# A change to a kernel

A Trainium2 kernel in raw Bass. Each change is traced through the code before it is run; then its result is given, and at the end why.

## The inputs

From the reference program:

~~~python
D_MODEL = 1024
BATCH = 1
SEQ = 256
DEPTH = 2
GRID_W = 64
ROPE_THETA = 10000.0
Q_BLOCK = 128
EPS = 1e-6
PLE_DIM = 256
MLA_HEADS = 8
MLA_Q_LORA = 256
MLA_KV_LORA = 128
MLA_NOPE = 64
MLA_ROPE = 32
MLA_V = 64
GLA_HEADS = 4
GLA_DK = 64
GLA_DV = 128
GLA_GATE_RANK = 16
GLA_GATE_NORM = 16.0
GLA_CHUNK = 64
GQA_HEADS = 16
GQA_KV_HEADS = 4
GQA_HEAD_DIM = 64
N_EXPERTS = 16
EC_CAPACITY_FACTOR = 2
EXPERT_FF = 1024
D_MIX = MLA_HEADS * MLA_V + GLA_HEADS * GLA_DV
EVEN_SPLITS = (MLA_Q_LORA, MLA_KV_LORA, MLA_ROPE,
               GLA_HEADS * GLA_DK, GLA_HEADS * GLA_DK, GLA_HEADS * GLA_DV,
               2 * GLA_GATE_RANK, GLA_HEADS * GLA_DV)
ODD_SPLITS = (GQA_HEADS * GQA_HEAD_DIM, GQA_KV_HEADS * GQA_HEAD_DIM, GQA_KV_HEADS * GQA_HEAD_DIM)
N_EVEN = (DEPTH + 1) // 2
N_ODD = DEPTH // 2
DEEPNORM_ALPHA = (2.0 * DEPTH) ** 0.25
DEEPNORM_BETA = (8.0 * DEPTH) ** -0.25
HEAD_DIM = 64
RET_HEADS = (3 * D_MODEL // 8) // HEAD_DIM
RET_CHUNK = 256
MOBA_TOPK = 3
def setup_inputs(seed=0):
    out = dict(first_inputs(seed))
    for name, value in second_inputs(seed + 1).items():
        if name != "x":
            out[name + "_2"] = value
    return out
def setup_inputs(seed=0):
    import zlib
    import numpy as np
    out = dict(_drawn_inputs(seed))
    spreads = {}
    factors = {'mla_q_norm': 8.0,
     'mla_kv_norm': 8.0,
     'gla_gate_w_fwd': 3.378,
     'gla_gate_b_fwd': 6.922,
     'gla_gate_w_bwd': 3.218,
     'gla_gate_b_bwd': 6.989,
     'gla_norm': 8.0,
     'gqa_q_norm': 8.0,
     'gqa_k_norm': 8.0,
     'ple_gate_b': 8.0,
     'ffn1_norm_2': 3.975,
     'conv_b_2': 2.946,
     'conv_ln_g_2': 28.35,
     'conv_ln_b_2': 26.001,
     'ffn2_norm_2': 5.069,
     'final_norm_2': 7.46,
     'mix_norm_2': 3.729}
    for name, (base, spread) in spreads.items():
        noise = np.random.default_rng([zlib.crc32(name.encode()), seed]).standard_normal(out[name].shape)
        drawn = base * np.exp(spread * noise) if base else spread * noise
        out[name] = __import__('jax').numpy.asarray(drawn.astype(out[name].dtype))
    for name, factor in factors.items():
        out[name] = (out[name] * factor).astype(out[name].dtype)
    return out
~~~

## The kernel

This version passes the check below. Parts that the changes do not touch are left out, as marked.

~~~python
import concourse.bass as bass
import concourse.mybir as mybir
import numpy as np
from concourse.alu_op_type import AluOpType as ALU
F32 = mybir.dt.float32
BF16 = mybir.dt.bfloat16
I32 = mybir.dt.int32
F32R = mybir.dt.float32r
ACT = mybir.ActivationFunctionType
AX = mybir.AxisListType.X
P = 128
SEQ = 256
TILES = SEQ // P
D = 1024
DC = D // P
DEPTH = 2
EPS = 1e-6
ALPHA = (2.0 * DEPTH) ** 0.25
BANK = 512
Q_LORA, KV_LORA, ROPE_A = 256, 128, 32
MLA_HEADS, NOPE, V_DIM = 8, 64, 64
MLA_QK = NOPE + ROPE_A
GLA_HEADS, DK, DV, RANK, CHUNK = 4, 64, 128, 16, 64
N_CHUNKS = SEQ // CHUNK
GLA_WIDTH = GLA_HEADS * DK
GATE_NORM = 16.0
# ... lines 27 to 35 left out
GQA_HEADS, KV_HEADS, HD = 16, 4, 64
# ... lines 37 to 41 left out
RET_HEADS, MOBA_HEADS, CONV_W, KERNEL = 6, 6, 256, 31
RW, MW = RET_HEADS * HD, MOBA_HEADS * HD
# ... lines 44 to 81 left out
        self.sem = nc.alloc_semaphore(name)
        self.base = 0
    def at(self, n):
        return self.base + n
    def advance(self, n):
        self.base += n
class Chain:
    def __init__(self, nc, name):
        self.sem = nc.alloc_semaphore(name)
# ... lines 91 to 103 left out
    def add(self, loads, index, n_loads=1):
# ... lines 105 to 108 left out
    def take(self, n):
        self.taken += n
        return self.taken - n
# ... lines 112 to 114 left out
        for dst, src in self.units[u][0](self.slot(u), index):
            sp.dma_start(dst, src).then_inc(self.arrived[u % WEIGHT_SLOTS], 16)
    def issue(self, sp):
        for u in range(self.issued, min(self.taken + WEIGHT_SLOTS, len(self.units))):
            if u >= WEIGHT_SLOTS:
                sp.wait_ge(self.used, u - WEIGHT_SLOTS + 1)
            self.load(sp, u, self.units[u][1])
            self.issued = u + 1
# ... lines 123 to 169 left out
    for layer in range(DEPTH):
# ... lines 171 to 179 left out
    for layer in range(DEPTH):
# ... lines 181 to 184 left out
def build_program(nc, t, out):
# ... lines 186 to 194 left out
    ln_params = sb("ln_params", 2, D)
    ident = sb("ident", P)
    chunk_masks = sb("chunk_masks", 4, P)
    rope_mla = sb("rope_mla", TILES, 2, ROPE_A // 2)
# ... lines 199 to 204 left out
    norm_cols = sb("norm_cols", DC)
    routers = sb("routers", DEPTH, DC, EXPERTS)
    stat = sb("stat", 128)
# ... lines 208 to 213 left out
    x_hi, x_lo = over("x_hi", "x_cols", 0, DC, SEQ), over("x_lo", "mix_cols", 0, DC, SEQ)
# ... lines 215 to 227 left out
    ps = nc.alloc_psum_tensor("psum", [P, 8, BANK], F32)
    signals = {}
    def signal(name):
        if name not in signals:
            signals[name] = Signal(nc, name)
        return signals[name]
    dve_chain, act_chain, pool_chain = (Chain(nc, n) for n in ("dve_chain", "act_chain", "pool_chain"))
    stream = WeightStream(nc, ring)
# ... lines 236 to 240 left out
    class Arena:
        def __init__(self, at=0):
            self.at = at
        def take(self, *dims):
            n = int(np.prod(dims))
            assert self.at + n <= arena_size, (self.at, n)
            flat = arena[:, self.at:self.at + n]
            self.at += n
            if len(dims) == 1:
                return flat
            names = "abcd"[:len(dims)]
            spec = f"p ({' '.join(names)}) -> p {' '.join(names)}"
            return flat.rearrange(spec, **dict(zip(names[1:], dims[1:])))
    def load_params(sp, *pairs):
        for dst, src in pairs:
            sp.dma_start(dst, src, allow_slow_non_contiguous=True).then_inc(params.sem, 16)
# ... lines 257 to 259 left out
    def params_ready(engine):
        engine.wait_ge(params.sem, params_count[0])
    def spread(row):
        return row.partition_broadcast(P) if len(row.shape) == 1 else row.broadcast_to([P, row.shape[-1]])
    with nc.Block() as block:
        @block.sync
# ... lines 266 to 271 stand in the diff
                (rope_mla[:, :, :, :], t["c_rope_mla"].rearrange("(a p) k f -> p a k f", p=P)),
                (rope_gqa[:, :, :, :], t["c_rope_gqa"].rearrange("(a p) k f -> p a k f", p=P)),
# ... lines 274 to 280 stand in the diff
        @block.gpsimd
        def _(pool):
# ... lines 283 to 298 stand in the diff
            if gain is not None:
                params_ready(act)
            for b in range(DC // 2):
                act.wait_ge(turned.sem, turned.at(b + 1))
                if gain is None:
                    last = act.copy(high[:, 2 * b:2 * b + 2, :], ps[:, b, :].rearrange("p (c q) -> p c q", c=2))
                else:
                    for c in (2 * b, 2 * b + 1):
                        last = act.activation(high[:, c, :], ps[:, b, c % 2 * SEQ:c % 2 * SEQ + SEQ], ACT.Copy,
                                              scale=gain[:, c:c + 1])
                last.then_inc(kept.sem, 1)
        def keep_low(dve):
            for b in range(DC // 2):
# ... lines 312 to 314 left out
                if gain is None:
                    dve.tensor_tensor(low[:, both, :], bank, high[:, both, :].bitcast(F32), ALU.subtract)
                else:
                    for c in (2 * b, 2 * b + 1):
                        dve.scalar_tensor_tensor(out=low[:, c, :], in0=ps[:, b, c % 2 * SEQ:c % 2 * SEQ + SEQ],
# ... lines 320 to 324 left out
    def to_columns(src, high, low, ahead, first_params=(), more_params=()):
        turn, keep_high, keep_low = column_steps(src, high, low)
        with nc.Block() as block:
            @block.sync
            def _(sp):
                load_params(sp, *first_params)
                stream.issue(sp)
                load_params(sp, *more_params)
            @block.tensor
            def _(pe):
                turn(pe)
            @block.scalar
            def _(act):
                keep_high(act)
                ahead.first_high(act)
            @block.vector
            def _(dve):
                keep_low(dve)
                ahead.first_low(dve)
        close_columns()
    class PartedProducts:
        def __init__(self, first, n, x_high, x_low, banks, parts=w_parts, freed=None,
                     x_made=None):
# ... lines 348 to 358 left out
        def part_high(self, act, i, half):
# ... lines 360 to 362 left out
            if k >= 2:
                act.wait_ge(self.done.sem, self.done.at(k - 1))
            src = self.raw(i, half)
            act.copy(self.w_hi[:, half, 0:src.shape[-1]], src).then_inc(self.high.sem, 1)
        def part_low(self, dve, i, half):
            src = self.raw(i, half)
            dve.wait_ge(self.high.sem, self.high.at(2 * i + half + 1))
            dve.tensor_tensor(self.w_lo[:, half, 0:src.shape[-1]], src, self.w_hi[:, half, 0:src.shape[-1]].bitcast(F32),
                              ALU.subtract).then_inc(self.low.sem if half == 0 else stream.used, 1)
# ... lines 372 to 375 left out
        def products(self, pe, i, only=None):
            width = self.width(i)
            for half in (range(2) if only is None else (only,)):
                high, low = (w[:, half, 0:DC // 2 * width].rearrange("p (c n) -> p c n", c=DC // 2) for w in
                             (self.w_hi, self.w_lo))
                for w_part, x_parts in ((high, (self.x_high, self.x_low)), (low, (self.x_high,))):
                    if w_part is high:
                        pe.wait_ge(self.high.sem, self.high.at(2 * i + half + 1))
                        if self.x_made is not None and i == 0:
                            pe.wait_ge(self.x_made.sem, self.x_made.at(half + 1))
                    elif half == 0:
                        pe.wait_ge(self.low.sem, self.low.at(i + 1))
# ... lines 388 to 400 left out
                last.then_inc(self.done.sem, 1)
        def wait(self, engine, i):
            engine.wait_ge(self.done.sem, self.done.at(2 * i + 2))
# ... lines 404 to 406 left out
        return PartedProducts(stream.taken, n, x_hi, x_lo, banks, freed=signal("projection_kept"))
    def project(job, dst, leading=0, extra=None, activated=None):
# ... lines 409 to 414 left out
            def _(sp):
                stream.issue(sp)
            @block.tensor
            def _(pe):
                for k in range(2 * units):
                    job.products(pe, k // 2, k % 2)
                    extra.get("tensor", nothing)(pe, k)
# ... lines 422 to 443 left out
            def _(dve):
                for k in range(2 * units):
                    if k > 1:
                        job.part_low(dve, k // 2, k % 2)
                    extra.get("vector", nothing)(dve, k)
            if "gpsimd" in extra:
                @block.gpsimd
                def _(pool):
                    extra["gpsimd"](pool)
        job.close()
        freed.advance(units * TILES)
    def inverse_root(pool, dst, sums, count):
        n = dst.shape[-1]
        pool_chain.link(pool, pool.tensor_scalar(dst, sums, 1.0 / count, EPS, ALU.mult, ALU.add))
        return pool.tensor_tensor(dst, dst, half_power[:, 0:n], ALU.pow)
    def rotate(engine, first, second, cos, sin, scratch, chain=dve_chain):
# ... lines 460 to 463 left out
        chain.link(engine, engine.tensor_tensor(sc, second, cos, ALU.mult))
        engine.tensor_tensor(first, fc, ss, ALU.subtract)
# ... lines 466 to 472 stand in the diff
        dve.wait_ge(wanted.sem, wanted.at(1))
        dve.wait_ge(got.sem, got.at(1))
        dve_chain.link(dve, dve.tensor_scalar(y[:, 0, :], y[:, 0, :], stats[:, 0, 12:13], stats[:, 0, 14:15],
                                              ALU.subtract, ALU.mult))
        for a in range(TILES):
# ... lines 478 to 484 stand in the diff
        pool_chain.link(pool, pool.tensor_scalar(root, stats[:, :, 13:14], 1.0, EPS, ALU.mult, ALU.add))
        pool_chain.link(pool, pool.tensor_tensor(root, root, half_power[:, 0:TILES].rearrange(
            "p (a u) -> p a u", u=1), ALU.pow))
        pool_chain.link(pool, pool.tensor_tensor(stats[:, :, 15:16], root, stats[:, :, 12:13], ALU.mult))
        pool.tensor_scalar(stats[:, :, 15:16], stats[:, :, 15:16], -1.0, None, ALU.mult).then_inc(got.sem, 1)
    def layer_norm_centre(act, y, stats, got, centred):
        act.wait_ge(got.sem, got.at(1))
        act.activation(y[:, 1, :], y[:, 1, :], ACT.Identity, scale=stats[:, 1, 14:15],
                       bias=stats[:, 1, 15:16]).then_inc(centred.sem, 1)
    def mix_products(job):
# ... lines 495 to 497 left out
        def dve_side(dve):
            for k in range(4):
                if k < 2:
                    chunks = slice(4 * k, 4 * k + 4)
                    dve_chain.link(dve, dve.tensor_copy(x_hi[:, chunks, :], mix_cols[:, chunks, :]))
                    dve.tensor_tensor(mix_lo[:, chunks, :], mix_cols[:, chunks, :], x_hi[:, chunks, :].bitcast(F32),
                                      ALU.subtract).then_inc(job.x_made.sem, 1)
                job.part_low(dve, k // 2, k % 2)
        return act_side, dve_side
    def mix_out_norm():
        wanted, got, centred = (signal(s) for s in ("root_wanted", "root_ready", "tile_centred"))
        job = PartedProducts(stream.take(2), D, x_hi, mix_lo, range(4), x_made=signal("mix_parts_made"))
        act_side, dve_side = mix_products(job)
        y = Arena().take(TILES, D)
        stats = stat[:, 0:32].rearrange("p (a k) -> p a k", a=TILES)
        with nc.Block() as block:
            @block.sync
            def _(sp):
                stream.issue(sp)
            @block.tensor
            def _(pe):
                job.products(pe, 0), job.products(pe, 1)
            @block.scalar
            def _(act):
                act_side(act)
                layer_norm_centre(act, y, stats, got, centred)
            @block.vector
            def _(dve):
                dve_side(dve)
                params_ready(dve)
                for h in range(2):
                    job.wait(dve, h)
                    cols = slice(h * BANK, (h + 1) * BANK)
# ... lines 531 to 539 left out
            def _(pool):
                layer_norm_root(pool, stats, wanted, got)
        job.close()
        job.x_made.advance(2), wanted.advance(1), got.advance(1), centred.advance(1)
    def attention(heads, q_of, k_of, v_of, mix_head, scale, masked, mem, beside=None):
# ... lines 545 to 548 left out
        scores, norm, turned, kept, summed, stored = (signal(s) for s in (
# ... lines 550 to 556 left out
        with nc.Block() as block:
            @block.sync
            def _(sp):
                stream.issue(sp)
            @block.tensor
            def _(pe):
# ... lines 563 to 569 left out
                def turn(h):
# ... lines 571 to 578 left out
                def sum_values(h):
                    pe.wait_ge(kept.sem, kept.at(h + 1))
                    if h >= 4:
                        pe.wait_ge(stored.sem, stored.at(h // 2 - 1))
# ... lines 583 to 669 left out
                def _(pool):
                    beside.gpsimd(pool)
# ... lines 672 to 675 left out
    def even_mixer():
# ... lines 677 to 681 left out
        job = projection(EVEN_IN)
        to_columns(x, x_hi, x_lo, job, more_params=load)
# ... lines 684 to 700 left out
        sums = stat[:, 0:4]
        roots = stat[:, 4:8]
        unit = stream.take(1)
        squared, rooted, scaled, turned, taken, ready, kept, k_made, qk_made, freed = (signal(s) for s in (
# ... lines 705 to 709 left out
        with nc.Block() as block:
            @block.sync
            def _(sp):
                sp.wait_ge(cleared.sem, cleared.at(1))
                load_params(sp, (gate_w[0:RANK, 0:GLA_WIDTH], t["gla_gate_w_fwd"][0]),
                            (gate_w[RANK:2 * RANK, GLA_WIDTH:], t["gla_gate_w_bwd"][0]),
                            (gate_w[2 * RANK:2 * RANK + 1, 0:GLA_WIDTH], t["gla_gate_b_fwd"]),
                            (gate_w[2 * RANK:2 * RANK + 1, GLA_WIDTH:], t["gla_gate_b_bwd"]),
                            (gla_gain, spread(t["gla_norm"][0])))
                stream.issue(sp)
            @block.scalar
            def _(act):
                for a in range(TILES):
                    act.activation(latent[:, a, 0:Q_LORA], h[:, a, O_CQ:O_CQ + Q_LORA], ACT.Square,
                                   accum_out=sums[:, a:a + 1])
                    last = act.activation(latent[:, a, Q_LORA:], h[:, a, O_CKV:O_CKV + KV_LORA], ACT.Square,
                                          accum_out=sums[:, 2 + a:3 + a])
                last.then_inc(squared.sem, 1)
                act.wait_ge(rooted.sem, rooted.at(1))
                act.wait_ge(squared.sem, squared.at(1))
                for a in range(TILES):
                    act.activation(latent[:, a, 0:Q_LORA], h[:, a, O_CQ:O_CQ + Q_LORA], ACT.Copy,
                                   scale=roots[:, a:a + 1])
                    last = act.activation(latent[:, a, Q_LORA:], h[:, a, O_CKV:O_CKV + KV_LORA], ACT.Copy,
                                          scale=roots[:, 2 + a:3 + a])
                last.then_inc(scaled.sem, 1)
                params_ready(act)
                for c in range(3):
                    act.wait_ge(turned.sem, turned.at(c + 1))
                    last = act.activation(latent_cols[:, c, :], ps[:, c, 0:SEQ], ACT.Copy,
                                          scale=norm_cols[:, c:c + 1])
# ... lines 741 to 744 left out
                for a in range(TILES):
                    if a == 0:
                        act.wait_ge(ready.sem, ready.at(1))
# ... lines 748 to 757 left out
                for g in range(MLA_HEADS):
                    act.wait_ge(turned.sem, turned.at(3 + g + 1))
                    dst = (q_cols if g < 4 else k_cols)[0:MLA_QK, 2 * (g % 4):2 * (g % 4) + 2, :]
                    act.copy(dst, ps[0:MLA_QK, g, :].rearrange("p (h q) -> p h q", h=2))
            @block.gpsimd
            def _(pool):
                pool.memset(gate_w, 0.0).then_inc(cleared.sem, 1)
                pool.wait_ge(cleared.sem, cleared.at(1))
                pool_chain.link(pool, pool.memset(lr_cols[2 * RANK:2 * RANK + 1, :], 1.0))
                pool.wait_ge(squared.sem, squared.at(1))
                inverse_root(pool, roots[:, 0:2], sums[:, 0:2], Q_LORA)
                inverse_root(pool, roots[:, 2:4], sums[:, 2:4], KV_LORA).then_inc(rooted.sem, 1)
            @block.tensor
            def _(pe):
# ... lines 772 to 775 left out
                pe.wait_ge(scaled.sem, scaled.at(1))
# ... lines 777 to 793 left out
                for a in range(TILES):
# ... lines 795 to 803 left out
                    last.then_inc(ready.sem if a == 0 else stream.used, 1)
                pe.wait_ge(qk_made.sem, qk_made.at(1))
                for g in range(MLA_HEADS):
                    src = q if g < 4 else k
                    for i in range(4):
                        hd, a = 2 * (g % 4) + i // 2, i % 2
                        last = pe.transpose(ps[0:MLA_QK, g, i * P:(i + 1) * P], src[:, a, hd, :], ident[:, :])
                    last.then_inc(turned.sem, 1)
            @block.vector
            def _(dve):
                half = ROPE_A // 2
                kpe = h[:, :, O_KPE:O_KPE + ROPE_A]
# ... lines 816 to 821 stand in the diff
                    dve.tensor_copy(k[:, a, :, NOPE:], kpe[:, a, :].rearrange("p (u r) -> p u r", u=1)
                                    .broadcast_to([P, MLA_HEADS, ROPE_A]))
# ... lines 824 to 826 left out
                dve.scalar_tensor_tensor(out=soft, in0=log_a, scalar=-2.0, in1=logits, op0=ALU.mult,
                                         op1=ALU.add).then_inc(logits_taken.sem, 1)
# ... lines 829 to 848 left out
    def gla(h, base, log_a, gain):
# ... lines 850 to 861 left out
        sums, roots = stat[:, 0:8], stat[:, 8:16]
        turned, taken, cums, exps, scaled, tails = (signal(s) for s in (
            "columns_turned", "columns_taken", "decays_summed", "decay_factors", "columns_decayed",
            "decayed_keys"))
        silus, gains, ups, states, atts, masked, outs, squares, rooted, normed, mixed = (signal(s) for s in (
            "gates_activated", "gates_scaled", "updates_ready", "states_ready", "chunk_scores", "chunk_scores_masked",
            "chunk_outputs", "squares_summed", "root_ready", "outputs_normed", "outputs_turned"))
        updates = [(d, pr, hh, n) for par in (1, 0) for d in range(2) for pr in range(pairs) for hh in range(2)
                   for n in range(par, N_CHUNKS, 2) if n != (N_CHUNKS - 1 if d == 0 else 0)]
        with nc.Block() as block:
            @block.sync
            def _(sp):
                stream.issue(sp)
            @block.tensor
            def _(pe):
# ... lines 877 to 894 left out
                for d in range(2):
                    pe.wait_ge(scaled.sem, scaled.at(d + 1))
# ... lines 897 to 917 left out
                for a in range(TILES):
                    for hd in range(GLA_HEADS):
                        pr, hh = hd // 2, hd % 2
                        bank = 4 + 2 * a + hh
                        cols = slice(pr * DV, (pr + 1) * DV)
# ... lines 923 to 934 left out
                pe.wait_ge(normed.sem, normed.at(1))
# ... lines 936 to 968 left out
            def _(pool):
                pool.wait_ge(squares.sem, squares.at(1))
                inverse_root(pool, roots, sums, DV).then_inc(rooted.sem, 1)
# ... lines 972 to 1031 left out
        job = projection(ODD_IN)
        to_columns(x, x_hi, x_lo, job, more_params=[(gains[:, 0, :], spread(t["gqa_q_norm"][0])),
                                               (gains[:, 1, :], spread(t["gqa_k_norm"][0])),
                                               (ln_params[:, 0, :], spread(t["ln1_g"][1])),
                                               (ln_params[:, 1, :], spread(t["ln1_b"][1]))])
# ... lines 1037 to 1041 left out
        squares = mem.take(TILES * most * HD)
# ... lines 1043 to 1045 left out
        squared, summed, rooted, doubled, turned = (signal(s) for s in (
            "squares_made", "squares_summed", "root_ready", "k_heads_doubled", "columns_turned"))
# ... lines 1048 to 1095 left out
        project(job, h, extra={"scalar": heads_on_scalar, "vector": heads_on_vector, "gpsimd": heads_on_gpsimd})
        with nc.Block() as block:
            @block.sync
            def _(sp):
                stream.issue(sp)
            @block.scalar
            def _(act):
                square_heads(act, 2)
                for b in range((GQA_HEADS // 2 + KV_HEADS) // 2):
                    act.wait_ge(turned.sem, turned.at(b + 1))
                    dst = q_cols[:, 2 * b:2 * b + 2, :] if b < GQA_HEADS // 4 else \
                        k_cols[:, 2 * b - GQA_HEADS // 2:2 * b - GQA_HEADS // 2 + 2, :]
                    act.copy(dst, ps[:, b, :].rearrange("p (c q) -> p c q", c=2))
            @block.vector
            def _(dve):
                sum_heads(dve, 2)
                rotate_heads(dve, 2)
                for a in range(TILES):
                    last = dve.tensor_copy(k_twice[:, a], heads_of(2, h)[:, a].rearrange("p h (u d) -> p h u d", u=1)
                                           .broadcast_to([P, KV_HEADS, 2, HD]))
                last.then_inc(doubled.sem, 1)
            @block.gpsimd
            def _(pool):
                root_heads(pool, 2)
            @block.tensor
            def _(pe):
                for b in range((GQA_HEADS // 2 + KV_HEADS) // 2):
                    if b == GQA_HEADS // 4:
                        pe.wait_ge(doubled.sem, doubled.at(1))
                    for i in range(2):
                        c = 2 * b + i
                        for a in range(TILES):
                            src = h[:, a, c * P:(c + 1) * P] if c < GQA_HEADS // 2 else \
                                k_twice[:, a, c - GQA_HEADS // 2].rearrange("p u d -> p (u d)")
                            last = pe.transpose(ps[:, b, i * SEQ + a * P:i * SEQ + (a + 1) * P], src, ident[:, :])
                    last.then_inc(turned.sem, 1)
# ... lines 1132 to 1174 left out
    def experts(layer):
# ... lines 1176 to 1179 left out
        rest = mem.take(TILES, D)
# ... lines 1181 to 1205 left out
        job = PartedProducts(stream.taken, D, gate_hi, gate_lo, range(4, 8), gate_w_parts)
# ... lines 1207 to 1235 left out
        with nc.Block() as block:
            @block.sync
            def _(sp):
                stream.issue(sp)
# ... lines 1240 to 1325 left out
            def _(dve):
# ... lines 1327 to 1374 left out
                for h in range(2):
                    for a in range(TILES):
                        cols = slice(h * BANK, (h + 1) * BANK)
                        dve.tensor_tensor(rest[:, a, cols], bias[:, cols], ps[:, 4 + 2 * h + a, :],
                                          ALU.add).then_inc(biased.sem, 1)
# ... lines 1380 to 1389 left out
            def _(pool):
                pool.memset(ones, 1.0).then_inc(ones_made.sem, 1)
# ... lines 1392 to 1405 left out
        with nc.Block() as block:
            @block.sync
            def _(sp):
                if tables:
                    tables.load(sp)
                with sp.Fori(0, EXPERTS - 1) as e:
                    for k in range(6):
                        sp.wait_ge(used, e * 6 + (first + k + 1))
                        stream.load(sp, first + k, e + 1)
                stream.issued = first + 6 * EXPERTS
                stream.issue(sp)
# ... lines 1417 to 1455 left out
            def _(act):
                if tables:
                    tables.sines(act)
                with act.Fori(0, EXPERTS) as e:
                    act.wait_ge(used, e * 6 + (first + 2))
                    act.activation(silu_g, ps[:, 4, 0:QW], ACT.Silu).then_inc(silued.sem, 1)
                    act.wait_ge(h_turned.sem, e + h_turned.at(1))
                    act.copy(hc, ps[:, 4, 0:2 * P].rearrange("p (i q) -> p i q", i=2)).then_inc(h_kept.sem, 1)
                    act.wait_ge(used, e * 6 + (first + 5))
                    act.copy(partial[:, 0:BANK], ps[:, 6, :]).then_inc(part_0.sem, 1)
            @block.vector
            def _(dve):
                for a in range(TILES):
                    dve.scalar_tensor_tensor(out=rest[:, a, :], in0=x[:, a, :], scalar=ALPHA, in1=rest[:, a, :],
                                             op0=ALU.mult, op1=ALU.add)
                if tables:
                    tables.reduce_angles(dve)
                with dve.Fori(0, EXPERTS) as e:
                    dve.wait_ge(silued.sem, e + silued.at(1))
                    dve.wait_ge(used, e * 6 + (first + 4))
                    dve.tensor_tensor(hidden, silu_g, ps[:, 5, 0:QW], ALU.mult).then_inc(hid.sem, 1)
                    dve.wait_ge(used, e * 6 + (first + 6))
                    dve.tensor_copy(partial[:, BANK:], ps[:, 7, :]).then_inc(part_1.sem, 1)
            @block.gpsimd
            def _(pool):
                with pool.Fori(0, EXPERTS) as e:
                    pool.wait_ge(used, e * 6 + (first - 2))
                    pool.tensor_copy(tokens_now.rearrange("p c (u s) -> p c u s", u=1),
                                     picked_cols[:, :, bass.ds(e, 1), :]).then_inc(token_set.sem, 1)
                    pool.wait_ge(used, e * 6 + (first + 1))
                    pool.tensor_copy(back_now.rearrange("p (u q) -> p u q", u=1),
                                     spread_back[:, bass.ds(e, 1), :]).then_inc(back_set.sem, 1)
        for s in (token_set, back_set, silued, hid, h_turned, h_kept, part_0, part_1):
            s.advance(EXPERTS)
# ... lines 1490 to 1495 stand in the diff
            def _(sp):
                stream.issue(sp)
            @block.vector
            def _(dve):
                params_ready(dve)
                for h in range(2):
                    for a in range(TILES):
                        cols = slice(h * BANK, (h + 1) * BANK)
                        last = dve.tensor_tensor(rest[:, a, cols], rest[:, a, cols], ps[:, 2 * h + a, :], ALU.add)
                dve_chain.link(dve, last)
                for h in range(2):
# ... lines 1507 to 1526 stand in the diff
                load_params(sp, (norm_cols[:, :], gain_row.rearrange("(c p) -> p c", p=P)), *more_params)
                stream.issue(sp)
            @block.tensor
            def _(pe):
# ... lines 1531 to 1555 stand in the diff
        silu_g = mem.take(2, SEQ)
        hidden = mem.take(2, SEQ)
# ... lines 1558 to 1563 stand in the diff
        body = WEIGHT_SLOTS
        trips = (steps_total - 4) // body
        assert trips * body == steps_total - 4
# ... lines 1567 to 1571 left out
        def down_weights(k):
            return stream.slot(first + k // 2 * 2 + 1)[:, k % 2 * D:(k % 2 + 1) * D]
# ... lines 1574 to 1597 left out
        with nc.Block() as block:
            @block.sync
            def _(sp):
                def reload(u, r):
                    sp.wait_ge(used, r * WEIGHT_SLOTS + (u - WEIGHT_SLOTS + 1))
                    for dst, src in stream.units[u][0](stream.slot(u), r * (WEIGHT_SLOTS // 2 * FG) + stream.units[u][1]):
                        sp.dma_start(dst, src).then_inc(stream.arrived[u % WEIGHT_SLOTS], 16)
                loads = (2 * F_GROUPS - WEIGHT_SLOTS) // WEIGHT_SLOTS
                with sp.Fori(0, loads) as r:
                    for k in range(WEIGHT_SLOTS):
                        reload(first + WEIGHT_SLOTS + k, r)
                stream.issued = first + WEIGHT_SLOTS * (loads + 1)
                stream.issue(sp)
            @block.tensor
            def _(pe):
# ... lines 1613 to 1615 left out
                def down(k, r):
# ... lines 1617 to 1622 left out
                    for a in range(TILES):
                        rows = slice(a * P, (a + 1) * P)
# ... lines 1625 to 1652 left out
            def _(act):
# ... lines 1654 to 1665 left out
                def step(k, r):
# ... lines 1667 to 1670 left out
                    if k < steps_total:
                        act.wait_ge(up_done.sem, shifted(r, body, up_done.at(k + 1)))
                        if k >= 2:
# ... lines 1674 to 1679 stand in the diff
                    dve.wait_ge(hi_up.sem, shifted(r, body, hi_up.at(k + 1)))
                    dve.tensor_tensor(up_lo[:, k % 2], up_weights(k), up_hi[:, k % 2].bitcast(F32), ALU.subtract
                                      ).then_inc(lo_up.sem if k % 2 == 0 else used, 1)
# ... lines 1683 to 1698 left out
                def step(k, r):
                    if k >= 1:
                        low_down(k - 1, r)
                    if k + 1 < steps_total:
                        low_up(k + 1, r)
                    if k < steps_total:
# ... lines 1705 to 1717 stand in the diff
        z = mem.take(TILES, IN_2)
        conv_mem = Arena(mem.at)
        decay = mem.take(RET_HEADS, TILES, SEQ)
# ... lines 1721 to 1727 left out
        after = mem.at
        scratch = mem.take(4, 2 * RET_HEADS * ROT_RET)
        moba_scratch = mem.take(TILES, 4, 2 * MOBA_HEADS * ROT_MOBA)
        centred, square, root = mem.take(2, SEQ), mem.take(2, SEQ), mem.take(2, SEQ)
# ... lines 1732 to 1783 left out
        job = projection(IN_2, range(6))
# ... lines 1785 to 1789 left out
        project(job, z, leading=2 * CONV_W, extra={"tensor": conv_on_tensor, "scalar": conv_on_scalar, "vector": conv_on_vector,
                   "gpsimd": conv_on_gpsimd},
            activated={o_ca: (CONV_W, ACT.Sigmoid), o_rg // BANK * BANK: (o_rg % BANK, ACT.Silu)})
# ... lines 1793 to 1797 left out
        means, centre_ready, sq, variances, rooted, scaled = (signal(s) for s in (
            "means_ready", "centred_ready", "squares_made", "variances_ready", "root_ready", "tokens_scaled"))
        with nc.Block() as block:
            @block.sync
            def _(sp):
                load_params(sp, (decay, t["c_decay"].rearrange("h a p q -> p h a q")))
                stream.issue(sp)
# ... lines 1805 to 1811 left out
            def _(act):
                act.wait_ge(centre_ready.sem, centre_ready.at(1))
                act.activation(square, centred, ACT.Square).then_inc(sq.sem, 1)
                act.wait_ge(variances.sem, variances.at(1))
                act.activation(root, ps[:, 7, :].rearrange("p (c q) -> p c q", c=2), ACT.Sqrt,
                               bias=EPS).then_inc(rooted.sem, 1)
# ... lines 1818 to 1821 left out
                act.wait_ge(scaled.sem, scaled.at(1))
                for c in range(2):
                    act.activation(mix_cols[:, 2 * RW // P + c, :], centred[:, c, :], ACT.Silu,
                                   scale=conv_norm[:, 0, c:c + 1], bias=conv_norm[:, 1, c:c + 1])
            @block.vector
            def _(dve):
# ... lines 1828 to 1838 left out
                dve.tensor_tensor(centred, centred, root, ALU.mult).then_inc(scaled.sem, 1)
            @block.gpsimd
            def _(pool):
                for a in range(TILES):
                    last = rotate_heads(pool, pool_chain, a, o_mq, moba_scratch[:, a], ROT_RET, ROT_MOBA)
                last.then_inc(rotated_moba.sem, 1)
# ... lines 1845 to 1867 left out
        squares = mem.take(TILES, RW)
        beside_mem = mem.at
        s_buf = Arena(beside_mem + 4 * TILES * SEQ).take(2, TILES, SEQ)
        sums, roots = stat[:, 64:64 + TILES * RET_HEADS], stat[:, 80:80 + TILES * RET_HEADS]
        ret_scores, decayed, outs, outs_kept, summed, rooted, normed, mixed = (signal(s) for s in (
# ... lines 1873 to 1875 left out
        class Retention:
            @staticmethod
            def tensor(pe, step):
# ... lines 1879 to 1902 left out
                elif step is None:
                    pe.wait_ge(normed.sem, normed.at(1))
# ... lines 1905 to 1910 left out
            def vector(dve, step):
# ... lines 1912 to 1922 left out
                elif step == 1:
                    dve.wait_ge(outs_kept.sem, outs_kept.at(1))
                    dve.tensor_reduce(sums.rearrange("p (a h) -> p a h", a=TILES),
                                      squares.rearrange("p a (h d) -> p a h d", d=HD), AX,
                                      ALU.add).then_inc(summed.sem, 1)
                elif step == 3:
                    dve.wait_ge(rooted.sem, rooted.at(1))
# ... lines 1930 to 1934 left out
                    dve.tensor_tensor(y, y, z[:, :, o_rg:o_rg + RW], ALU.mult).then_inc(normed.sem, 1)
            @staticmethod
            def scalar(act, step):
                if step == -1:
                    act.wait_ge(outs.sem, outs.at(RET_HEADS))
                    act.copy(y, ps[:, 4:4 + TILES, 0:RW])
                    act.activation(squares, ps[:, 4:4 + TILES, 0:RW], ACT.Square).then_inc(outs_kept.sem, 1)
                elif step is None:
# ... lines 1943 to 1946 left out
            def gpsimd(pool):
                pool.wait_ge(summed.sem, summed.at(1))
                inverse_root(pool, roots, sums, HD).then_inc(rooted.sem, 1)
        half = lambda i: slice(i % 2 * HD, i % 2 * HD + HD)
        attention(MOBA_HEADS, lambda i: qk_cols[half(i), 2 * rc + i // 2, :],
                  lambda i: qk_cols[half(i), 3 * rc + i // 2, :],
                  lambda i, b: z[:, b, o_mv + i * HD:o_mv + (i + 1) * HD], RET_HEADS, HD ** -0.5, True,
                  Arena(beside_mem), beside=Retention)
        ret_scores.advance(RET_HEADS), decayed.advance(RET_HEADS), outs.advance(RET_HEADS)
        for s in (outs_kept, summed, rooted, normed, mixed):
# ... lines 1957 to 1962 stand in the diff
                stream.issue(sp)
            @block.tensor
            def _(pe):
                job.products(pe, 0), job.products(pe, 1)
# ... lines 1967 to 1972 stand in the diff
                for h in range(2):
# ... lines 1974 to 1987 stand in the diff
                load_params(sp, (ln_params[:, 0, :], spread(t["final_norm_2"])))
                for a in range(TILES):
# ... lines 1990 to 2004 stand in the diff
                dve.wait_ge(rooted.sem, rooted.at(1))
                for a in range(TILES):
                    dve.scalar_tensor_tensor(out=normed[:, a, :], in0=x[:, a, :], scalar=roots[:, a:a + 1],
                                             in1=ln_params[:, 0, :], op0=ALU.mult, op1=ALU.mult).then_inc(done.sem, 1)
# ... lines 2009 to 2015 left out
    for layer in range(DEPTH):
        ffn(t["ffn1_norm_2"][layer])
        second_mixer(layer)
        ffn(t["ffn2_norm_2"][layer])
# ... lines 2020 to 2038 left out
~~~

## The check

Each version is built for the chip and then run in the instruction-level simulator with its race detector on. The run must end, and the outputs must be finite and agree with the reference within bounds. A version can fail by a data race, a semaphore race, a deadlock, NaN or inf, wrong values, a read of memory that it has not written, or a refusal by the build. The simulator fills memory that was never written with NaN and refuses most reads of bytes that still belong to an earlier tile. The race detector takes semaphore waits and drains, with what follows from them, as order. Queue order serves between TensorE's matmuls and transposes, except in the row-tile case below; on another engine it does not order a compute instruction's write after an earlier compute instruction's read, whatever the distance. It also counts as data races, when nothing orders them, two engines on one PSUM bank and 32-partition quadrant, reads included; two matmuls from different row tiles of one tiling mode into one bank and quadrant; and two Pool instructions in which different Q7 cores both read or both write the same 16 partitions, the cores being counted from each operand's start partition. A wait on an engine's compute instruction covers its earlier compute instructions. Most reads of SBUF or PSUM bytes last written under another tensor's name are refused, padding included.

## Change 1, to the kernel above

~~~diff
--- before.py
+++ after.py
@@ -266,6 +266,7 @@
         def _(sp):
             sp.dma_start(x[:, :, :], t["x"][0].rearrange("(a p) d -> p a d", p=P)).then_inc(setup_loaded.sem, 16)
             sp.dma_start(ident[:, :], t["c_ident"]).then_inc(setup_loaded.sem, 16)
+            stream.issue(sp)
             load_params(
                 sp,
                 (chunk_masks[:, :, :], t["c_chunk_masks"]),
@@ -274,7 +275,6 @@
                 (causal[:, :], t["c_causal"]),
                 (group_mean[:, :], t["c_group_mean"]),
             )
-            stream.issue(sp)
             for layer in range(DEPTH):
                 sp.dma_start(routers[:, layer], t["router_w"][layer].rearrange("(c p) e -> p c e", p=P)
                              ).then_inc(routers_loaded.sem, 16)
@@ -283,16 +283,20 @@
             pool.memset(ones_row[:, :], 1.0)
             pool.memset(zeros_bf[:, :], 0.0)
             pool.memset(half_power[:, :], -0.5)
-    def column_steps(src, high, low, gain=None, src_ready=()):
+    def column_steps(src, high, low, gain=None, root_diag=None, roots_ready=None):
         turned, kept = signal("columns_turned"), signal("columns_high_kept")
         def turn(pe):
             setup_ready(pe)
-            for ready in src_ready:
-                pe.wait_ge(ready.sem, ready.at(1))
+            if roots_ready is not None:
+                pe.wait_ge(roots_ready.sem, roots_ready.at(1))
             for c in range(DC):
                 for a in range(TILES):
-                    last = pe.transpose(ps[:, c // 2, (c % 2) * SEQ + a * P:(c % 2) * SEQ + (a + 1) * P],
-                                        src[:, a, c * P:(c + 1) * P], ident[:, :])
+                    dst = ps[:, c // 2, (c % 2) * SEQ + a * P:(c % 2) * SEQ + (a + 1) * P]
+                    rows = src[:, a, c * P:(c + 1) * P]
+                    if roots_ready is None:
+                        last = pe.transpose(dst, rows, ident[:, :])
+                    else:
+                        last = pe.matmul(dst, rows, root_diag[:, a, :], start=True, stop=True)
                 if c % 2:
                     last.then_inc(turned.sem, 1)
         def keep_high(act):
@@ -466,7 +470,7 @@
         return engine.tensor_tensor(second, fs, sc, ALU.add)
     def norm_stats(dve, y, stats, h, a):
         return dve.bn_stats(stats[:, a, 6 * h:6 * h + 6], y[:, a, h * BANK:(h + 1) * BANK])
-    def layer_norm_steps(dve, y, stats, wanted, got, centred):
+    def layer_norm_steps(dve, y, stats, wanted, got, centred, updated=None):
         for a in range(TILES):
             last = dve.bn_aggr(stats[:, a, 12:14], stats[:, a, 0:12])
         last.then_inc(wanted.sem, 1)
@@ -478,7 +482,9 @@
             if a == 1:
                 dve.wait_ge(centred.sem, centred.at(1))
             dve_chain.link(dve, dve.tensor_tensor(y[:, a, :], y[:, a, :], ln_params[:, 0, :], ALU.mult))
-            dve.tensor_tensor(x[:, a, :], y[:, a, :], ln_params[:, 1, :], ALU.add)
+            last = dve.tensor_tensor(x[:, a, :], y[:, a, :], ln_params[:, 1, :], ALU.add)
+            if updated is not None:
+                last.then_inc(updated.sem, 1)
     def layer_norm_root(pool, stats, wanted, got):
         pool.wait_ge(wanted.sem, wanted.at(1))
         root = stats[:, :, 14:15]
@@ -816,6 +822,7 @@
                 small = [scratch[:, i, 0:TILES * half].rearrange("p (a f) -> p a f", a=TILES) for i in range(4)]
                 dve.wait_ge(lr_turned.sem, lr_turned.at(1))
                 dve.tensor_copy(lr_cols[0:2 * RANK, :], ps[0:2 * RANK, 7, 0:SEQ]).then_inc(lr_kept.sem, 1)
+                params_ready(dve)
                 dve_chain.link(dve, rotate(dve, kpe[:, :, 0:half], kpe[:, :, half:], rope_mla[:, :, 0, :],
                                            rope_mla[:, :, 1, :], small))
                 for a in range(TILES):
@@ -1490,6 +1497,7 @@
         if tables:
             tables.reduced.advance(1)
         wanted, got, centred = signal("root_wanted"), signal("root_ready"), signal("tile_centred")
+        updated = signal("tiles_updated") if layer == DEPTH - 1 else None
         stats = stat[:, 0:32].rearrange("p (a k) -> p a k", a=TILES)
         with nc.Block() as block:
             @block.sync
@@ -1507,20 +1515,28 @@
                     for a in range(TILES):
                         last = norm_stats(dve, rest, stats, h, a)
                 dve_chain.link(dve, last)
-                layer_norm_steps(dve, rest, stats, wanted, got, centred)
+                layer_norm_steps(dve, rest, stats, wanted, got, centred, updated)
             @block.scalar
             def _(act):
                 layer_norm_centre(act, rest, stats, got, centred)
+                if updated is not None:
+                    sum_squares(act, updated)
             @block.gpsimd
             def _(pool):
                 layer_norm_root(pool, stats, wanted, got)
         wanted.advance(1), got.advance(1), centred.advance(1)
-    def rms_columns(gain_row, normed_at, ahead, more_params=()):
-        normed = Arena(normed_at).take(TILES, D)
-        sums, roots = stat[:, 0:TILES], stat[:, TILES:2 * TILES]
-        squares, rooted = signal("squares_summed"), signal("root_ready")
-        scaled = [signal(f"tile_{a}_scaled") for a in range(TILES)]
-        turn, keep_high, keep_low = column_steps(normed, x_hi, x_lo, gain=norm_cols, src_ready=scaled)
+        if updated is not None:
+            updated.advance(TILES)
+    square_sums, square_roots = stat[:, 112:112 + TILES], stat[:, 114:114 + TILES]
+    def sum_squares(act, updated):
+        for a in range(TILES):
+            act.wait_ge(updated.sem, updated.at(a + 1))
+            act.activation(Arena(a * D).take(D), x[:, a, :], ACT.Square, accum_out=square_sums[:, a:a + 1])
+    def rms_columns(gain_row, diag_at, ahead, more_params=()):
+        root_diag = Arena(diag_at).take(TILES, P)
+        rooted, spread_out = signal("root_ready"), signal("root_diagonals_ready")
+        turn, keep_high, keep_low = column_steps(x, x_hi, x_lo, gain=norm_cols, root_diag=root_diag,
+                                               roots_ready=spread_out)
         with nc.Block() as block:
             @block.sync
             def _(sp):
@@ -1531,25 +1547,20 @@
                 turn(pe)
             @block.scalar
             def _(act):
-                for a in range(TILES):
-                    last = act.activation(normed[:, a, :], x[:, a, :], ACT.Square, accum_out=sums[:, a:a + 1])
-                last.then_inc(squares.sem, 1)
                 ahead.first_high(act)
-                act.wait_ge(rooted.sem, rooted.at(1))
-                act.activation(normed[:, 0, :], x[:, 0, :], ACT.Copy, scale=roots[:, 0:1]).then_inc(scaled[0].sem, 1)
                 keep_high(act)
             @block.vector
             def _(dve):
+                dve.wait_ge(rooted.sem, rooted.at(1))
+                for a in range(TILES):
+                    last = dve.tensor_scalar(root_diag[:, a, :], ident[:, :], square_roots[:, a:a + 1], None, ALU.mult)
+                last.then_inc(spread_out.sem, 1)
                 ahead.first_low(dve)
-                dve.wait_ge(rooted.sem, rooted.at(1))
-                dve.tensor_scalar(normed[:, 1, :], x[:, 1, :], roots[:, 1:2], None,
-                                  ALU.mult).then_inc(scaled[1].sem, 1)
                 keep_low(dve)
             @block.gpsimd
             def _(pool):
-                pool.wait_ge(squares.sem, squares.at(1))
-                inverse_root(pool, roots, sums, D).then_inc(rooted.sem, 1)
-        squares.advance(1), rooted.advance(1), scaled[0].advance(1), scaled[1].advance(1)
+                inverse_root(pool, square_roots, square_sums, D).then_inc(rooted.sem, 1)
+        rooted.advance(1), spread_out.advance(1)
         close_columns()
     def ffn(gain_row):
         mem = Arena(13312)
@@ -1558,6 +1569,7 @@
         steps_total = 2 * F_GROUPS
         first = stream.taken
         used = stream.used
+        updated = signal("tiles_updated")
         names = ("up_high_kept", "up_low_kept", "down_high_kept", "down_low_kept", "up_products_ready",
                  "down_products_done", "ffn_gates_activated", "hidden_parts_made")
         hi_up, lo_up, hi_down, lo_down, up_done, down_done, silued, made = (signal(n) for n in names)
@@ -1674,6 +1686,7 @@
                             act.wait_ge(made.sem, shifted(r, 3 * body, made.at(3 * k - 5)))
                         act.activation(silu_g[:, k % 2, :], ps[:, 4 + k % 2, 0:SEQ], ACT.Silu).then_inc(silued.sem, 1)
                 all_steps(act, step, steps_total + 1)
+                sum_squares(act, updated)
             @block.vector
             def _(dve):
                 def low_up(k, r):
@@ -1705,13 +1718,15 @@
                         hidden_parts(k, r)
                 all_steps(dve, step, steps_total + 1)
                 dve.wait_ge(down_done.sem, down_done.at(steps_total))
-                for h in range(2):
-                    for a in range(TILES):
+                for a in range(TILES):
+                    for h in range(2):
                         cols = slice(h * BANK, (h + 1) * BANK)
-                        dve.scalar_tensor_tensor(out=x[:, a, cols], in0=ps[:, 2 * h + a, :], scalar=0.5,
-                                                 in1=x[:, a, cols], op0=ALU.mult, op1=ALU.add)
+                        last = dve.scalar_tensor_tensor(out=x[:, a, cols], in0=ps[:, 2 * h + a, :], scalar=0.5,
+                                                        in1=x[:, a, cols], op0=ALU.mult, op1=ALU.add)
+                    last.then_inc(updated.sem, 1)
         for s in (hi_up, hi_down, up_done, down_done, silued):
             s.advance(steps_total)
+        updated.advance(TILES)
         lo_up.advance(F_GROUPS), lo_down.advance(F_GROUPS), made.advance(3 * steps_total)
     def second_mixer(layer):
         mem = Arena()
@@ -1957,6 +1972,7 @@
             s.advance(1)
         job = PartedProducts(stream.take(2), D, x_hi, mix_lo, range(4), x_made=signal("mix_parts_made"))
         act_side, dve_side = mix_products(job)
+        updated = signal("tiles_updated")
         with nc.Block() as block:
             @block.sync
             def _(sp):
@@ -1967,6 +1983,7 @@
             @block.scalar
             def _(act):
                 act_side(act)
+                sum_squares(act, updated)
             @block.vector
             def _(dve):
                 dve_side(dve)
@@ -1974,14 +1991,15 @@
                     job.wait(dve, h)
                     for a in range(TILES):
                         cols = slice(h * BANK, (h + 1) * BANK)
-                        dve.tensor_tensor(x[:, a, cols], x[:, a, cols], ps[:, 2 * h + a, :], ALU.add)
+                        last = dve.tensor_tensor(x[:, a, cols], x[:, a, cols], ps[:, 2 * h + a, :], ALU.add)
+                        if h == 1:
+                            last.then_inc(updated.sem, 1)
         job.close()
-        job.x_made.advance(2)
+        job.x_made.advance(2), updated.advance(TILES)
     def final_norm():
         normed = Arena().take(TILES, D)
-        sums, roots = stat[:, 0:TILES], stat[:, TILES:2 * TILES]
-        squares, rooted, done, stored = (signal(s) for s in ("squares_summed", "root_ready", "tokens_scaled",
-                                                            "output_stored"))
+        roots = square_roots
+        rooted, done, stored = (signal(s) for s in ("root_ready", "tokens_scaled", "output_stored"))
         with nc.Block() as block:
             @block.sync
             def _(sp):
@@ -1990,15 +2008,9 @@
                     sp.wait_ge(done.sem, done.at(a + 1))
                     sp.dma_start(out[0, a * P:(a + 1) * P, :], normed[:, a, :]).then_inc(stored.sem, 16)
                 sp.wait_ge(stored.sem, 16 * TILES)
-            @block.scalar
-            def _(act):
-                for a in range(TILES):
-                    last = act.activation(normed[:, a, :], x[:, a, :], ACT.Square, accum_out=sums[:, a:a + 1])
-                last.then_inc(squares.sem, 1)
             @block.gpsimd
             def _(pool):
-                pool.wait_ge(squares.sem, squares.at(1))
-                inverse_root(pool, roots, sums, D).then_inc(rooted.sem, 1)
+                inverse_root(pool, roots, square_sums, D).then_inc(rooted.sem, 1)
             @block.vector
             def _(dve):
                 params_ready(dve)
~~~

### Trace

1. Hunks in order.
 - Setup: `stream.issue(sp)` moves ahead of the constant loads, on `params.sem` and the `arrived` semaphores.
 - `column_steps`: the transpose becomes a matmul with `root_diag` when `roots_ready` is given; banks 0 to 3.
 - `layer_norm_steps`: optional increment of `updated` per tile.
 - `even_mixer`: `params_ready(dve)` before the first rotation.
 - `experts`: for layer 1, signal `tiles_updated` and `sum_squares` on the scalar engine.
 - New `square_sums` (stat 112:114) and `square_roots` (stat 114:116); scratch at arena 0 to 2047.
 - `rms_columns`: no scaled copy of x; `root_diag` is 256 floats at `diag_at`.
 - `ffn`: final update loops swapped to a outer, with increments and `sum_squares`.
 - `second_mixer` tail: the same increments and sums.
 - `final_norm`: scalar block removed, sums taken from stat 112:114.

2. Setup order. Could a constant now be read before it lands? The stream's first units need no `used` wait (`if u >= WEIGHT_SLOTS`), so the sync queue does not stall. The first printed use of such a constant is `rope_mla` in `even_mixer`. The Trainium skill's DMA page says completion is not FIFO per issuing engine, so an `arrived` wait proves nothing about it; only the full semaphore count does. The new `params_ready(dve)` stands directly before `rotate(...)`. `chunk_masks`, `causal` and `rope_gqa` come in later blocks or later on the same vector queue. Their earlier uses, if any, would lie in left-out lines.

3. Can that new wait hang or be ambiguous? Its target is `params_count[0]`, taken after the sync body has been traced, so it includes the five gate loads. Those wait for `cleared.at(1)`, which `pool.memset(gate_w, 0.0)` gives with nothing in front of it. Sync issues the loads before its own `stream.issue`, so no `used` wait is in front of them. The scalar engine already waits for this same total in this block, and no later load is printed there. The wait ends, at a full total.

4. Matmul algebra. `pe.matmul(dst, rows, root_diag[:, a, :], start=True, stop=True)` has `rows` = x[128 tokens, 128 features] stationary and the diagonal [128, 128] moving. The output at (m, n) is sum over k of x[k, m]·diag[k, n] = x[n, m]·root[n]: the transpose of the normed tile. Zeros off the diagonal add nothing while x is finite. Both operands are read as SBUF tiles, `ps` is F32, and N=128 fits one bank.

5. Does `start=True` four times in one bank destroy results? For bank 0: c=0,a=0 writes 0:128; c=0,a=1 128:256; c=1,a=0 256:384; c=1,a=1 384:512. Per the PSUM page, the start flag clears bits over the bank, not data, and nothing accumulates afterwards. Every quarter keeps its value. The increment still comes after odd c, four in all, as `turned.at(b + 1)` expects.

6. Order in `rms_columns`. Pool: `inverse_root` with no wait, then `rooted`. Vector: `wait_ge(rooted...at(1))`, two `tensor_scalar` into `root_diag`, `spread_out` +1 on the second, which covers the first. PE: `setup_ready`, then `roots_ready.at(1)`. Scalar: `first_high` waits on weights, then `keep_high` waits on `turned`. Vector's `first_low` waits on `first_high`, which depends on no vector output printed here. No cycle.

7. Who orders the sums for Pool? `square_sums` is written by the scalar engine in the preceding block. The old code had the scalar engine read x in this block without a wait although the vector engine wrote it in the block before; the end of a Block is therefore what orders these accesses, and it serves the sums too. `ident` on the vector engine: PE passed `setup_ready` in the first `to_columns` block, so the load is ordered before later blocks.

8. Is each sum fresh? Layer 1 of `experts` feeds the first `ffn`; that `ffn` feeds the mixer's norm; the mixer tail feeds the second `ffn`; that feeds the next layer's `ffn` or `final_norm`. Every update of x printed on this path recomputes the sums. The last expert layer is `layer == DEPTH - 1` = 1, matching. Printed stat ranges in the mixer are 64:76 and 80:92; the norm uses 0:32. Left-out attention uses of stat could touch 112:116 only between a norm's use and the next sum, where both are dead.

9. `ffn` tail. Vector waits `down_done.at(steps_total)`, then a=0,h=0 (bank 0), a=0,h=1 (bank 2), increment 1; a=1 banks 1 and 3, increment 2. Scalar waits 1, squares x[:, 0] into arena 0:1024; waits 2, squares x[:, 1] into 1024:2048. Might that scratch overwrite live split weights? `ffn` allocates from 13312, so split weights may lie below. The last down product is complete before increment 1, the vector's own low-part work is earlier on its queue, and the scalar's earlier writes were consumed by those products. All users are finished.

10. Mixer tail. Increments come only for h=1: a=0 gives 1, a=1 gives 2. By then `job.wait(dve, 1)` has passed, so all products have read `mix_lo` and the split weights. x[:, 0, 0:512] was written by an earlier vector instruction, covered by the wait. `z` is dead. Do the rotary tables survive? `z = mem.take(TILES, IN_2)` starts at arena 0 in each mixer and is wider than 2048 in all, so nothing kept between layers can live there.

11. `experts` tail. `layer_norm_steps` increments after the x[:, 0] write, then after x[:, 1]. Scratch 0:1024 is written after increment 1, while the vector engine may still read `rest[:, 1]`. If `rest` starts at arena 0, `rest[:, 1]` is 1024:2048 and is overwritten only after increment 2. The four lines before `rest = mem.take(TILES, D)` are left out, so its base is not shown; only a base that puts `rest[:, 1]` inside 0:1024, or partly there, would race, and `rest[:, 1]` begins at least 1024 floats in. That excludes any overlap of `rest[:, 1]` with 0:1024.

12. And `rest[:, 0]` or the second scratch tile? `rest[:, 0]` was last read before increment 1 and `rest[:, 1]` before increment 2, so any overlap is ordered. The centring write by the scalar engine was waited for through `centred` before the vector's last reads.

13. Counts. `updated` gets 2 per block and `advance(TILES)` follows in all three places, guarded in `experts`. `rooted` and `spread_out` get 1 and advance 1. The removed `squares` wait, increment and advance vanish together in `rms_columns`; in `final_norm` the wait goes with its increment. `final_norm` keeps `rooted.at(1)` on the vector engine, and Pool still increments.

14. `root_diag` space. The region at `diag_at` formerly held 2048 floats beside the same `first_high`/`first_low` writes; 256 floats are a subset. The call sites are left out; the parameter keeps its position. Pool's two instructions stay linked by `pool_chain`, and the `tensor_scalar` scalar is a [P, 1] F32 operand in SBUF.

15. Weighing. No fault is established. The riskiest access is the squares scratch at arena 0:2048 in the expert tail; `act.wait_ge(updated.sem, updated.at(a + 1))` together with the base bound of step 11 closes it. What remains is in left-out lines. The forecast is that the version passes.

Verdict before the run: it passes the check (chance of passing: 85 in 100).

### Result

The version passed the check.

## Why change 1 passed

A near version failed with a data race:

~~~text
RaceCondition: Single-core race (core 0)
READ(rope_mla) without proper synchronization with prior op WRITE(rope_mla) that updates params_loaded to 32, but this READ only waited on params_loaded >= 0. The prior op is SDMA packets on HWDGE queue of SP (qSPDynamicHW) engines 0,1,2,3,4,5,6,7,8,9,10,11,12,13,14,15 (#10 on engine 0).
Prior Instruction I-82 :  SP DMACopy out=[dt.float32@rope_mla_set:[[64, 128], [32, 2], [1, 32]]] in=[dt.float32@in_c_rope_mla_set:[[32, 128], [4096, 2], [1, 32]]] queue=qSPDynamicHW mode=Copy oob_is_err=True cce_op=AluOpType.bypass single_packet=False ant_dge_precooked=True  update:S[params_loaded]+=16
[cut]
~~~

From that version to this one:

~~~diff
--- before.py
+++ after.py
@@ -823,4 +823,5 @@
                 dve.wait_ge(lr_turned.sem, lr_turned.at(1))
                 dve.tensor_copy(lr_cols[0:2 * RANK, :], ps[0:2 * RANK, 7, 0:SEQ]).then_inc(lr_kept.sem, 1)
+                params_ready(dve)
                 dve_chain.link(dve, rotate(dve, kpe[:, :, 0:half], kpe[:, :, half:], rope_mla[:, :, 0, :],
                                            rope_mla[:, :, 1, :], small))
~~~

The change most easily breaks in the setup block. `stream.issue(sp)` now stands before the `load_params(` call that brings `rope_mla`, so the first weights no longer follow the constants. The vector engine reads `rope_mla[:, :, 0, :]` in `rotate` in `even_mixer`. The added `params_ready(dve)` stands between the `lr_kept` copy and that rotation and waits for the full count on `params.sem`.

The near version lacks only that line. Its message names the write to `rope_mla` that brings `params_loaded` to 32, and a read that "only waited on params_loaded >= 0". The vector engine therefore had no order from the constant load to the read.

Before the change the same read stood without the wait. There the constants were issued ahead of the weights. Likely the waits on weight arrival carried the order: the Trainium skill's DMA page says a semaphore increment lands only after every earlier write from that SDMA engine. The blamed load used engines 0 to 15, so weight loads on all 16 would cover it. The weight shapes and that wait are left out.

The deciding rule is the checker's, shown by the message: a read of loaded bytes needs a wait chain that covers the load. The moved sums are ordered by `updated`, `rooted` and `spread_out`, with block ends between the blocks (inferred from the passing code).

On a chip. No chip run of this version is shown, and a pass in the simulator leaves that open.

The trace in hindsight. The forecast was right. Steps 2 and 3 decided it: they found the reordered load and the full-count wait before `rotate`.

Step 2 is too broad in "an `arrived` wait proves nothing about it". That holds for the weights now issued ahead of the constants, but not for every later load. The DMA page makes each increment land after all earlier writes from its SDMA engine, so a full wait on a later 16-engine load would cover the constants. That likely protected the old order.

Steps 2, 8, 9 and 14 leaned partly on left-out lines: other constant uses, stat use in attention, the place of the split weights, and the calls with `diag_at`. Step 11 lacked the base of `rest`, but its argument holds for any base. The pass settles these doubts for the checker. Step 7 inferred block-end order from the earlier code.

To carry over. When weight loads are moved ahead of constant loads on one DMA queue, list each engine's first read of every constant and check that it waits on the constants' own semaphore or has another wait chain that covers the load, since a later weight load's wait may have covered it before.
